# A change to a kernel

A Trainium2 kernel in raw Bass. Each change is traced through the code before it is run; then its result is given, and at the end why.

## The inputs

From the reference program:

~~~python
D_MODEL = 1024
BATCH = 1
SEQ = 2048
DEPTH = 1
D_MIX = D_MODEL
D_LRU = D_MIX // 2
LRU_HEADS = 8
LRU_HEAD_DIM = D_LRU // LRU_HEADS
LRU_CONV = 4
LRU_C = 8.0
D_POOL = D_MIX - D_LRU
POOL_WINDOWS = (2, 4, 8, 16)
POOL_GROUPS = len(POOL_WINDOWS)
POOL_GROUP_DIM = D_POOL // POOL_GROUPS
D_IN = 2 * D_LRU + D_POOL
D_FF = 3 * D_MODEL
FFN_CONV = 3
D_PLE = 256
EPS = 1e-6
kernel_name = 'hybrid_rglru_pool_block'
_drawn_inputs = setup_inputs
def setup_inputs(seed: int = 0) -> dict:
    key = jax.random.key(seed)
    ks = jax.random.split(key, 26)
    f32 = jnp.float32
    def nrm(k, shape, fan_in):
        return jax.random.normal(k, shape, f32) * (fan_in ** -0.5)
    def gain(k, shape):
        return 1.0 + 0.05 * jax.random.normal(k, shape, f32)
    def small(k, shape):
        return 0.02 * jax.random.normal(k, shape, f32)
    a_target = jax.random.uniform(ks[9], (DEPTH, D_LRU), f32, 0.9, 0.999)
    base = a_target ** (1.0 / LRU_C)
    lam = jnp.log(base) - jnp.log1p(-base)
    return {
        'x': jax.random.normal(ks[0], (BATCH, SEQ, D_MODEL), f32),
        'p': jax.random.normal(ks[1], (DEPTH, BATCH, SEQ, D_PLE), f32),
        'g_mix': gain(ks[2], (DEPTH, D_MODEL)),
        'w_in': nrm(ks[3], (DEPTH, D_MODEL, D_IN), D_MODEL),
        'w_conv_lru': nrm(ks[4], (DEPTH, LRU_CONV, D_LRU), LRU_CONV),
        'b_conv_lru': small(ks[5], (DEPTH, D_LRU)),
        'w_a': nrm(ks[6], (DEPTH, LRU_HEADS, LRU_HEAD_DIM, LRU_HEAD_DIM), LRU_HEAD_DIM),
        'b_a': small(ks[7], (DEPTH, D_LRU)),
        'w_x': nrm(ks[8], (DEPTH, LRU_HEADS, LRU_HEAD_DIM, LRU_HEAD_DIM), LRU_HEAD_DIM),
        'b_x': small(ks[10], (DEPTH, D_LRU)),
        'lam': lam,
        'w_pool': nrm(ks[11], (DEPTH, POOL_GROUPS, POOL_GROUP_DIM, POOL_GROUP_DIM), POOL_GROUP_DIM),
        'b_pool': small(ks[12], (DEPTH, D_POOL)),
        'pool_scale': gain(ks[13], (DEPTH, D_POOL)),
        'w_out': nrm(ks[14], (DEPTH, D_MIX, D_MODEL), D_MIX),
        'g_ffn': gain(ks[15], (DEPTH, D_MODEL)),
        'w_up': nrm(ks[16], (DEPTH, D_MODEL, 2 * D_FF), D_MODEL),
        'w_conv_ffn': nrm(ks[17], (DEPTH, FFN_CONV, 2 * D_FF), FFN_CONV),
        'b_conv_ffn': small(ks[18], (DEPTH, 2 * D_FF)),
        'w_down': nrm(ks[19], (DEPTH, D_FF, D_MODEL), D_FF),
        'g_ple': gain(ks[20], (DEPTH, D_MODEL)),
        'w_ple_gate': nrm(ks[21], (DEPTH, D_MODEL, D_MODEL), D_MODEL),
        'b_ple_gate': small(ks[22], (DEPTH, D_MODEL)),
        'w_ple_proj': nrm(ks[23], (DEPTH, D_PLE, D_MODEL), D_PLE),
        'g_final': gain(ks[24], (D_MODEL,)),
    }
def setup_inputs(seed=0):
    import zlib
    import numpy as np
    out = dict(_drawn_inputs(seed))
    spreads = {}
    factors = {'b_a': 36.713,
     'b_x': 28.019,
     'b_pool': 4.837,
     'b_conv_ffn': 4.577,
     'g_ple': 8.0,
     'b_ple_gate': 47.963}
    for name, (base, spread) in spreads.items():
        noise = np.random.default_rng([zlib.crc32(name.encode()), seed]).standard_normal(out[name].shape)
        drawn = base * np.exp(spread * noise) if base else spread * noise
        out[name] = __import__('jax').numpy.asarray(drawn.astype(out[name].dtype))
    for name, factor in factors.items():
        out[name] = (out[name] * factor).astype(out[name].dtype)
    return out
~~~

## The kernel

This version passes the check below. Parts that the changes do not touch are left out, as marked.

~~~python
from contextlib import ExitStack
import concourse.bass as bass
from concourse import mybir
F32 = mybir.dt.float32
F32R = mybir.dt.float32r
ALU = mybir.AluOpType
ACT = mybir.ActivationFunctionType
P = 128
SEQ, D = 2048, 1024
BLOCK = 1024
BLOCKS = SEQ // BLOCK
BANK = 512
HALVES = BLOCK // BANK
DT = D // P
GROUPS = 4
WINDOWS = (2, 4, 8, 16)
HALO_POOL = 16
LRU_TAPS, FFN_TAPS = 4, 3
HALO_LRU, HALO_FFN = LRU_TAPS - 1, FFN_TAPS - 1
LRU_C = 8.0
EPS = 1e-6
FF = 3 * D
FT = FF // P
PLE_TILES = 2
PP_EACH = 2
CHUNK = 4
CHUNKS = FT // CHUNK
KP = 4
PANEL_COLS = KP * P
RING = 4
RAW_RING = 5
SLOTS = 4
WIDE = BLOCK + HALO_POOL
AHEAD_DOWN = 3
POOL_ORDER = (0, 2, 3, 1)
Y_ORDER = [t for m in range(GROUPS) for t in (GROUPS + POOL_ORDER[m], m)]
B11, B12, T1, T2, B22, T3, B21, T4 = "B11", "B12", "T1", "T2", "B22", "T3", "B21", "T4"
PRODUCTS = (("P1", B11), ("P5", T1), ("P6", T2), ("P3", B22), ("P7", T3), ("P2", B21), ("P4", T4))
OP_AT = {B11: 4, B12: 5, B21: 1, B22: 2, T1: 3, T2: 0, T3: 6, T4: 5}
STEP, SLOT, TURN, PANEL = {}, {}, {}, {}
PANEL_STEP, PANEL_RAW, PANEL_SUM, RAW_FREE, RAW_WHAT = [], [], [], [], []
FREED = {}
def plan():
    jobs = 0
    closing = []
    def job(*key):
        nonlocal jobs
        SLOT[key], TURN[key] = jobs % SLOTS, jobs // SLOTS
        jobs += 1
    def step(*key):
        STEP[key] = len(STEP) + 1
    def raw(what):
        RAW_WHAT.append(what)
        RAW_FREE.append(0)
        return len(RAW_WHAT) - 1
    def panel(key, r, summed=None):
        PANEL[key] = len(PANEL_RAW)
        PANEL_RAW.append(r)
        PANEL_SUM.append(summed)
        PANEL_STEP.append(None)
        closing.append(None)
        for i in (r, *(summed or ())):
            if i is not None:
                RAW_FREE[i] = len(PANEL_RAW)
    def close(key, at, owner):
        PANEL_STEP[PANEL[key]] = at
        closing[PANEL[key]] = owner
    def projection(b, name, m):
        job(b, name, m)
        for i in range(2):
            panel((b, name, m, i), raw((name, m, i)))
        for i in range(2):
            step(b, name, m, i)
            close((b, name, m, i), STEP[b, name, m, i], (b, name, m))
    def small(b, name, m):
        job(b, name, m)
        step(b, name, m)
    def stat(b, n):
        job(b, "stat", n)
        step(b, "stat", n)
    for b in range(BLOCKS):
        for m in range(GROUPS):
            if m != 1:
                projection(b, "L", m)
            if m == 0 and b:
                stat(b, 0)
                stat(b - 1, 3)
# ... lines 88 to 154 left out
NRAW = len(RAW_WHAT) // BLOCKS
RAW_AT = {(i // NRAW, *what): i for i, what in enumerate(RAW_WHAT)}
SUMS = [sum(s is not None for s in PANEL_SUM[:n + 1]) for n in range(len(PANEL_SUM))]
PAIRS = FT - 1
RMS_ORDER = [(0, 0), (0, 1), (0, 2), (1, 0), (0, 3), (1, 1), (1, 2), (1, 3)]
COLS = {}
def _cols():
    at = 0
    for name, n in (("g_mix", DT), ("g_ffn", DT), ("g_ple", DT), ("g_final", DT), ("w_lru", LRU_TAPS * GROUPS),
                    ("b_lru", GROUPS), ("b_a", GROUPS), ("b_x", GROUPS), ("lam", GROUPS), ("b_pool", GROUPS),
                    ("pool_scale", GROUPS), ("b_gate", DT), ("ffn", FT * 2 * (FFN_TAPS + 1))):
        COLS[name] = at
        at += n
    return at
NPAR = _cols()
X_SQUARES = {3: range(0, 3), 4: range(3, 6), 5: range(6, 8)}
class Chain:
    def __init__(self, eng, sem):
        self.eng, self.sem, self.k = eng, sem, 0
    def mark(self, ins):
        ins.then_inc(self.sem, 1)
        self.k += 1
        return self.k
    def link(self, ins):
        self.eng.wait_ge(self.sem, self.mark(ins))
def build(nc, xT, pT, wpan, par_d, outT, pp_d):
    with ExitStack() as ctx:
        base = (nc.sbuf_base + 63) // 64 * 64
        at = base
        def place(name, shape, dt=F32, offset=None):
            nonlocal at
            size = 4
            for n in shape[1:]:
                size *= n
            if offset is not None:
                return nc.alloc_sbuf_tensor_at(name, shape, dt, offset=offset)
            t = nc.alloc_sbuf_tensor_at(name, shape, dt, offset=at)
            at += (size + 31) // 32 * 32
            return t
        def sem(name):
            return ctx.enter_context(nc.semaphore(name))
        KB = 1024
# ... lines 197 to 205 left out
        XN = place("XN", [P, DT, BLOCK], F32, U0 + 64 * KB)
        XQ = place("XQ", [P, 4, BLOCK], F32, U0 + 96 * KB)
        F0 = at
        Yhi = place("Yhi", [P, DT, BLOCK], F32R)
        UN = place("UN", [P, DT, BLOCK], F32, F0)
        f_split = place("f_split", [P, 2, CHUNK, BLOCK], F32R, F0)
        PPR = place("PPR", [P, 4, BLOCK], F32, F0)
        RS2 = place("RS2", [P, BLOCK], F32, F0 + 16 * KB)
        H = place("H", [P, DT, BLOCK])
# ... lines 215 to 218 left out
        WG = place("WG", [P, BLOCK + 4])
        WV = place("WV", [P, WIDE])
        AG = place("AG", [P, WIDE])
        AV = place("AV", [P, WIDE])
# ... lines 223 to 231 left out
        slot = [ctx.enter_context(nc.psum_tensor(f"slot{i}", [P, BLOCK], F32)) for i in range(SLOTS)]
        G, PO, R, I, S, T = (H[:, k, :] for k in range(6))
# ... lines 234 to 268 left out
        end_rs, end_ready = sem("end_rs"), sem("end_ready")
        sp_dve, sp_act = sem("sp_dve"), sem("sp_act")
        def rms_tile(n):
            return (XQ[:, 3, :], XQ[:, 0, :], RS2[:], XQ[:, 1, :])[n]
        def rms_count(b, n):
            return RMS_ORDER.index((b, n)) + 1
        def col(name, i):
            return par[:, COLS[name] + i:COLS[name] + i + 1]
        def tap(q, stream, t):
            return col("ffn", (2 * q + stream) * (FFN_TAPS + 1) + t)
        def source(n):
            r = PANEL_RAW[n]
            return wsum[:] if r is None else raw[r % RAW_RING][:]
        def landed(r):
            return panel_in[r % RAW_RING], 16 * (r // RAW_RING + 1)
        def op_half(name, half):
            return ops[:, OP_AT[name], half, :, :]
        def b_tile(k, half):
            first = OP_AT[B11 if k < KP else B21]
            return ops[:, first:first + 2, half, k % KP, :]
        def un_half(k_half, h):
            return UN[:, KP * k_half:KP * (k_half + 1), h * BANK:(h + 1) * BANK]
        def halves(ap):
            return ap.rearrange("p (h t) -> p h t", h=HALVES)
        def half_of(h):
            return slice(h * BANK, (h + 1) * BANK)
        def free(key):
            return slot_free[SLOT[key]], TURN[key]
        def out_of(key):
            return slot_free[SLOT[key]], TURN[key] + 1
        def psum(key):
            return slot[SLOT[key]]
# ... lines 301 to 307 left out
            def panels_to(last):
                nonlocal loaded
                while loaded <= min(last, len(RAW_WHAT) - 1):
                    r = loaded
                    if r >= RAW_RING:
                        sync.wait_ge(panel_lo, RAW_FREE[r - RAW_RING])
                    sync.dma_start(raw[r % RAW_RING][:], wpan[r % NRAW]).then_inc(panel_in[r % RAW_RING], 16)
                    loaded += 1
            def x_load(b, tile, sems):
                for i in range(4):
                    sync.dma_start(tile[:, 2 * i:2 * i + 2, :], x_tiles[b, :, 2 * i:2 * i + 2, :]
                                   ).then_inc(sems[i], 16)
            def outputs(b):
                for m in range(DT):
                    sync.wait_ge(out_ready, b * DT + m + 1)
                    sync.dma_start(out_tiles[b, :, m, :], H[:, m, :]).then_inc(out_written[m // 2], 16)
# ... lines 324 to 358 left out
        def _(pe):
            def step(mm, *key):
                mm.then_inc(pe_step, 1)
            def passes(n):
                return (whi[n % RING], 0), (whi[n % RING], 1), (wlo[n % RING], 0)
            def tile_products(ps, n, at_k, mov, first, last):
                w = slice(at_k * P, (at_k + 1) * P)
                for i, (stat_, part) in enumerate(passes(n)):
                    for h in range(HALVES):
                        mm = pe.matmul(ps[:, h * BANK:(h + 1) * BANK], stat_[:, w], mov(part, h),
                                       start=first and i == 0, stop=last and i == 2)
                return mm
            def wide(hi, lo, k):
                return lambda part, h: (lo if part else hi)[:, k, h * BANK:(h + 1) * BANK]
            def projection(key, hi, lo, ready=None):
                b, name, m = key
                pe.wait_ge(*free(key)) if TURN[key] else None
                for i in range(2):
                    n = PANEL[(*key, i)]
                    pe.wait_ge(panel_lo, n + 1)
                    for k in range(KP):
                        if ready is not None:
                            pe.wait_ge(*ready(i * KP + k))
                        mm = tile_products(psum(key), n, k, wide(hi, lo, i * KP + k), i == 0 and k == 0,
                                           i == 1 and k == KP - 1)
                    mm.then_inc(pe_step, 1)
            def stat(b, n):
                key = (b, "stat", n)
                if n:
                    pe.wait_ge(ss_added, b * (3 * (DT - 1)) + n * (DT - 1))
                else:
                    pe.wait_ge(xss_added, (b + 1) * (DT - 1))
                pe.wait_ge(*free(key)) if TURN[key] else None
                for h in range(HALVES):
                    t = slice(h * BANK, (h + 1) * BANK)
                    mm = pe.matmul(psum(key)[:, t], means[:], AV[:, t] if n else XQ[:, 0, t], start=True, stop=True)
                mm.then_inc(pe_step, 1)
            def small(b, name, i, tile, m, ready):
                key, n = (b, name, m), PANEL[b, "small", m]
                pe.wait_ge(panel_lo, n + 1)
                pe.wait_ge(ready, b * GROUPS + m + 1)
                pe.wait_ge(*free(key)) if TURN[key] else None
                tile_products(psum(key), n, i, wide(Yhi, Ylo, tile), True, True).then_inc(pe_step, 1)
            def ple_projection(b, m):
                key, n = (b, "pp", m), PANEL[b, "pp", m // PP_EACH]
                pe.wait_ge(panel_lo, n + 1)
                pe.wait_ge(*free(key))
                for k in range(PLE_TILES):
                    if m == 0:
                        pe.wait_ge(p_ready, b * PLE_TILES + k + 1)
                    mm = tile_products(psum(key), n, (m % PP_EACH) * PLE_TILES + k,
                                       lambda part, h, k=k: p_split[:, part, k, h * BANK:(h + 1) * BANK],
                                       k == 0, k == PLE_TILES - 1)
                mm.then_inc(pe_step, 1)
# ... lines 413 to 426 left out
            def product(b, q, name, operand, ps, first):
                n = PANEL[b, q, name]
                pe.wait_ge(panel_lo, n + 1)
                hi, lo = op_half(operand, 0), op_half(operand, 1)
                for k in range(KP):
                    w = slice(k * P, (k + 1) * P)
                    for i, (stat_, part) in enumerate(passes(n)):
                        mm = pe.matmul(ps, stat_[:, w], (lo if part else hi)[:, k, :],
                                       start=first and k == 0 and i == 0,
                                       stop=k == KP - 1 and i == 2, skip_group_check=not first)
                mm.then_inc(pe_step, 1)
            def pair(b, q):
                xy, z = (b, "XY", q), (b, "Z", q)
                s = b * PAIRS + q - 1
                X, Y, Z = psum(xy)[:, 0:BANK], psum(xy)[:, BANK:BLOCK], psum(z)[:, 0:BANK]
                def t_formed(i):
                    if q == 1:
                        pe.wait_ge(t_ready, b * 4 + i)
# ... lines 445 to 468 left out
                    pe.wait_ge(f_ready, b * FT + c * CHUNK + k + 1)
                    mm = tile_products(psum(key), n, k,
                                       lambda part, h, k=k: f_split[:, part, k, h * BANK:(h + 1) * BANK],
                                       k == 0, k == KP - 1)
                if k1 == KP:
                    mm.then_inc(pe_step, 1)
            pe.wait_ge(zeroed, 1)
            for b in range(BLOCKS):
                for m in range(GROUPS):
                    if m != 1:
                        projection((b, "L", m), Uhi, Ulo,
                                   (lambda k: (u_ready, b * 2 * DT + k + 1)) if m == 0 else None)
                    if m == 0 and b:
                        stat(b, 0)
                        stat(b - 1, 3)
                    projection((b, "P", m), Uhi, Ulo)
                    if m == 0:
                        if b == 0:
                            stat(b, 0)
                        projection((b, "G", m), Uhi, Ulo)
                    small(b, "a", 0, 2 * m + 1, m, gates_in)
                    small(b, "x", 1, 2 * m + 1, m, gates_in)
                    projection((b, *(("G", m) if m else ("L", 1))), Uhi, Ulo)
                    small(b, "pool", 2, 2 * m, m, pool_in)
                for m in range(DT):
                    projection((b, "out", m), Yhi, Ylo,
                               (lambda k: (y_ready, b * DT + k + 1)) if m == 0 else None)
                for m in range(DT):
                    ple_projection(b, m)
                    if m == 1:
                        stat(b, 1)
                for c in range(CHUNKS):
                    for q in range(c * CHUNK, (c + 1) * CHUNK):
                        if q == 0:
                            first_pair(b)
                        else:
                            pair(b, q)
                    for m in range(AHEAD_DOWN):
                        down(b, c, m, 0, KP - 1)
                    for m in range(AHEAD_DOWN):
                        down(b, c, m, KP - 1, KP)
                    for m in range(AHEAD_DOWN, DT):
                        down(b, c, m, 0, KP)
                for m in range(DT):
                    projection((b, "pg", m), Uhi, Ulo,
                               (lambda k: (u_ready, b * 2 * DT + DT + k + 1)) if m == 0 else None)
                    if m == 0:
                        stat(b, 2)
            key = (BLOCKS - 1, "stat", 3)
            pe.wait_ge(*free(key))
            for h in range(HALVES):
                pe.wait_ge(end_ss, h + 1)
                pe.matmul(psum(key)[:, half_of(h)], means[:], AV[:, half_of(h)], start=True, stop=True
                          ).then_inc(pe_step, 1)
        @block.scalar
        def _(act):
            def hi(n):
                if n >= RING:
                    act.wait_ge(pe_step, PANEL_STEP[n - RING])
                if PANEL_RAW[n] is None:
                    act.wait_ge(panel_sum, SUMS[n])
                else:
                    act.wait_ge(*landed(PANEL_RAW[n]))
                nc.scalar.activation(whi[n % RING][:], source(n), ACT.Copy).then_inc(panel_hi, 1)
            def refill(*key):
                for n in FREED.get(key, ()):
                    hi(n)
            def load_table(function):
                i = (ACT.Ln, ACT.Sigmoid, ACT.Sqrt, ACT.Gelu_apprx_tanh).index(function)
                nc.scalar.activation(table_first[:, i:i + 1], eps_t, function)
            def square(b, n, m):
                if m >= 2:
                    act.wait_ge(ss_added, b * (3 * (DT - 1)) + (n - 1) * (DT - 1) + m - 1)
                nc.scalar.activation((AG if m else AV)[:, 0:BLOCK], H[:, m, :], ACT.Square).then_inc(sq_ready, 1)
            def x_square(b, m):
                if m % 2 == 0:
                    act.wait_ge(x_in[m // 2], b * 16 + 16)
                if m >= 4:
                    act.wait_ge(xss_added, b * (DT - 1) + m - 3)
                nc.scalar.activation(XQ[:, (m - 1) % 3 + 1 if m else 0, :], XN[:, m, :], ACT.Square
                                     ).then_inc(xsq_ready, 1)
            def x_hi(b, m):
                if m % 2 == 0:
                    act.wait_ge(x_in[m // 2], b * 16 + 16)
                nc.scalar.activation(Uhi[:, m, :], XN[:, m, :], ACT.Copy, scale=col("g_mix", m)).then_inc(u_hi, 1)
            def rms(b, n):
                key = (b, "stat", n)
                load_table(ACT.Ln)
                act.wait_ge(pe_step, STEP[key])
                r = rms_tile(n)
                nc.scalar.activation(r, psum(key)[:], ACT.Ln, bias=eps_t).then_inc(ln_ready, 1)
                act.wait_ge(ln_ready, rms_count(b, n))
                nc.scalar.activation(r, r, ACT.Exp, scale=-0.5).then_inc(rms_ready, 1)
            act.wait_ge(par_in, 16)
            lam = par[:, COLS["lam"]:COLS["lam"] + GROUPS]
            nc.scalar.activation(sp[:, 0:GROUPS], lam, ACT.Abs).then_inc(sp_act, 1)
            act.wait_ge(sp_act, 1)
            nc.scalar.activation(sp[:, 0:GROUPS], sp[:, 0:GROUPS], ACT.Exp, scale=-1.0).then_inc(sp_act, 1)
            x_hi(0, 0)
            hi(0)
            hi(1)
            for m in range(1, 5):
                x_hi(0, m)
            hi(2)
            hi(3)
            for m in range(5, DT):
                x_hi(0, m)
            for m in range(DT):
                x_square(0, m)
            act.wait_ge(zeroed, 1)
            act.wait_ge(sp_dve, 1)
            def mix(b):
                rms(b, 0)
                if b:
                    rms(b - 1, 3)
                for m in range(GROUPS):
                    X = X_tiles[m]
                    done = b * GROUPS + m + 1
                    refill(b, "L", m) if m != 1 else None
                    act.wait_ge(zl_ready, done)
                    nc.scalar.activation(X, WG[:, HALO_LRU:HALO_LRU + BLOCK], ACT.Identity,
                                         bias=col("b_lru", m), scale=col("w_lru", 4 * m + 3)).then_inc(xc_sum, 1)
                    act.wait_ge(xc_ready, done)
                    nc.scalar.activation(Yhi[:, 2 * m + 1, :], X, ACT.Copy).then_inc(xh_ready, 1)
                    refill(b, "P", m)
                    if m == 0:
                        refill(b, "G", m)
                    load_table(ACT.Sigmoid)
                    if b and m == 0:
                        for i in range(4):
                            act.wait_ge(out_written[i], b * 32)
                    a, x, pool = (b, "a", m), (b, "x", m), (b, "pool", m)
                    act.wait_ge(pe_step, STEP[a])
                    nc.scalar.activation(R, psum(a)[:], ACT.Sigmoid, bias=col("b_a", m)).then_inc(slot_free[SLOT[a]], 1)
                    act.wait_ge(pe_step, STEP[x])
                    nc.scalar.activation(I, psum(x)[:], ACT.Sigmoid, bias=col("b_x", m)).then_inc(slot_free[SLOT[x]], 1)
                    act.wait_ge(*out_of(a))
                    nc.scalar.activation(S, R, ACT.Tanh, scale=decay[:, m:m + 1]).then_inc(tanh_ready, 1)
                    nc.scalar.activation(R, R, ACT.Exp, scale=ndecay[:, m:m + 1]).then_inc(decay_ready, 1)
                    act.wait_ge(decay_ready, done)
                    nc.scalar.activation(T, R, ACT.Square).then_inc(asq_ready, 1)
                    act.wait_ge(pooled_raw, done)
                    g = POOL_ORDER[m]
                    src = AV if g % 2 == 0 else AG
                    nc.scalar.activation(Yhi[:, 2 * m, :], src[:, HALO_POOL:WIDE], ACT.Copy).then_inc(pooled_hi, 1)
                    load_table(ACT.Sqrt)
                    act.wait_ge(onemin_ready, done)
                    nc.scalar.activation(S, S, ACT.Sqrt).then_inc(mult_ready, 1)
                    load_table(ACT.Gelu_apprx_tanh)
                    act.wait_ge(*out_of((b, "G", m)))
                    nc.scalar.activation(G, G, ACT.Gelu_apprx_tanh).then_inc(gelu_ready, 1)
                    act.wait_ge(pe_step, STEP[pool])
                    nc.scalar.activation(PO, psum(pool)[:], ACT.Identity, bias=pbs[:, g:g + 1],
                                         scale=col("pool_scale", g)).then_inc(slot_free[SLOT[pool]], 1)
                    refill(*pool)
                    act.wait_ge(*out_of(pool))
                    nc.scalar.activation(Yhi[:, 2 * m, :], PO, ACT.Copy).then_inc(y_hi, 1)
                    act.wait_ge(y_raw, done)
                    nc.scalar.activation(Yhi[:, 2 * m + 1, :], S, ACT.Copy).then_inc(y_hi, 1)
            def keep_pp(b, m):
                key, i = (b, "pp", m), m % 3
                if b * DT + m >= 3:
                    act.wait_ge(pp_out[i], 16 * pp_turn(b, m))
                act.wait_ge(pe_step, STEP[key])
                nc.scalar.activation(XQ[:, 1 + i, :], psum(key)[:], ACT.Copy).then_inc(slot_free[SLOT[key]], 1)
                act.wait_ge(*out_of(key))
                act.dma_start(pp_d[m], XQ[:, 1 + i, :]).then_inc(pp_out[i], 16)
            def pp_turn(b, m):
                return b * len(range(m % 3, DT, 3)) + m // 3
            def out_phase(b):
                for m in range(DT):
                    refill(b, "out", m)
                    if m == 1:
                        act.wait_ge(p_in, b * 32 + 32)
                        act.wait_ge(pe_step, STEP[b, "G", GROUPS - 1, 1])
                        for k, tile in enumerate((WG, WV)):
                            nc.scalar.activation(p_split[:, 0, k, :], tile[:, 0:BLOCK], ACT.Copy).then_inc(p_hi, 1)
                    act.wait_ge(*out_of((b, "out", m)))
                    square(b, 1, m)
            def b_hi_tile(b, k):
                act.wait_ge(un_ready, b * DT + k + 1)
                nc.scalar.activation(b_tile(k, 0), halves(UN[:, k, :]), ACT.Copy).then_inc(b_hi, 1)
            def t_hi_half(b, i, name):
                act.wait_ge(t_sum, b * 4 + i)
                half = {T1: (0, 0), T3: (0, 1), T2: (1, 1), T4: (1, 0)}[name]
                nc.scalar.activation(op_half(name, 0), un_half(*half), ACT.Copy).then_inc(t_hi, 1)
            def halo_in(b, q, stream, tile):
                i = (2 * q + stream) * HALO_FFN
                nc.scalar.copy(tile[:, 0:HALO_FFN], halo_ffn[:, i:i + HALO_FFN])
            def halo_kept(b, q, stream, tile):
                i = (2 * q + stream) * HALO_FFN
                nc.scalar.copy(halo_ffn[:, i:i + HALO_FFN], tile[:, BLOCK:BLOCK + HALO_FFN])
            def gate_sum(b, q):
                if q:
                    act.wait_ge(*out_of((b, "Z", q)))
                    act.wait_ge(c11, b * PAIRS + q)
                else:
                    act.wait_ge(*out_of((b, "gate", 0)))
                if b + 1 < BLOCKS:
                    halo_kept(b, q, 0, WG)
                if b or q:
                    act.wait_ge(f_raw, b * FT + q)
                nc.scalar.activation(AG[:, 0:BLOCK], WG[:, HALO_FFN:HALO_FFN + BLOCK], ACT.Identity,
                                     bias=tap(q, 0, 3), scale=tap(q, 0, 2)).then_inc(g_sum, 1)
            def val_sum(b, q):
                if q:
                    act.wait_ge(*out_of((b, "XY", q)))
                    act.wait_ge(c22, b * PAIRS + q)
                else:
                    act.wait_ge(*out_of((b, "val", 0)))
                if b + 1 < BLOCKS:
                    halo_kept(b, q, 1, WV)
                if b or q:
                    act.wait_ge(f_ready, b * FT + q)
                nc.scalar.activation(AV[:, 0:BLOCK], WV[:, HALO_FFN:HALO_FFN + BLOCK], ACT.Identity,
                                     bias=tap(q, 1, 3), scale=tap(q, 1, 2)).then_inc(v_sum, 1)
            def gelu(b, q):
                act.wait_ge(g_conv, b * FT + q + 1)
                nc.scalar.activation(AG[:, 0:BLOCK], AG[:, 0:BLOCK], ACT.Gelu_apprx_tanh).then_inc(g_act, 1)
            def f_hi_tile(b, q):
                act.wait_ge(f_raw, b * FT + q + 1)
                nc.scalar.activation(f_split[:, 0, q % CHUNK, :], AV[:, 0:BLOCK], ACT.Copy).then_inc(f_hi, 1)
            def snap_p1(b, q):
                act.wait_ge(pe_step, STEP[b, q, "P1"])
                act.wait_ge(g_conv, b * FT + q)
                if b:
                    halo_in(b, q, 0, WG)
                nc.scalar.activation(WG[:, HALO_FFN:HALO_FFN + BANK], psum((b, "XY", q))[:, 0:BANK], ACT.Copy
                                     ).then_inc(snapped, 1)
            def snap_p5(b, q):
                act.wait_ge(pe_step, STEP[b, q, "P5"])
                act.wait_ge(v_conv, b * FT + q)
                if b:
                    halo_in(b, q, 1, WV)
                nc.scalar.activation(WV[:, HALO_FFN + BANK:HALO_FFN + BLOCK], psum((b, "Z", q))[:, 0:BANK], ACT.Copy
                                     ).then_inc(snapped, 1)
            def snap_u2(b, q):
                act.wait_ge(pe_step, STEP[b, q, "P6"])
                nc.scalar.activation(WG[:, HALO_FFN + BANK:HALO_FFN + BLOCK], psum((b, "XY", q))[:, 0:BANK], ACT.Copy
                                     ).then_inc(snapped, 1)
            def c21_out(b, q):
                key = (b, "XY", q)
                act.wait_ge(pe_step, STEP[b, q, "P4"])
                act.wait_ge(c11, b * PAIRS + q)
                nc.scalar.activation(WV[:, HALO_FFN:HALO_FFN + BANK], psum(key)[:, 0:BANK], ACT.Copy
                                     ).then_inc(slot_free[SLOT[key]], 1)
            def first_pair(b):
# ... lines 716 to 719 left out
                hi(c0)
                rms(b, 1)
                keep_pp(b, 2)
                keep_pp(b, 3)
# ... lines 724 to 792 left out
            def ffn(b):
                for c in range(CHUNKS):
# ... lines 795 to 803 left out
                    gelu(b, q)
                    refill(b, q, "P4")
                    f_hi_tile(b, q)
                    for m in range(DT):
                        if m < DT - 1 or c == CHUNKS - 1:
                            refill(b, "down", c, m)
                        if c == CHUNKS - 1:
                            act.wait_ge(*out_of((b, "down", c, m)))
# ... lines 812 to 816 left out
            def ple(b):
                rms(b, 2)
                load_table(ACT.Sigmoid)
                for m in range(DT):
                    key = (b, "pg", m)
                    if m == DT - 1:
                        last_tile(b)
                        break
                    refill(*key)
                    act.wait_ge(*out_of(key))
                    nc.scalar.activation(WG[:, 0:BLOCK], WG[:, 0:BLOCK], ACT.Sigmoid, bias=col("b_gate", m)
                                         ).then_inc(sg_ready, 1)
                    act.wait_ge(h_done, b * DT + m + 1)
                    square(b, 3, m)
                    if m in X_SQUARES and b + 1 < BLOCKS:
                        for k in X_SQUARES[m]:
                            x_square(b + 1, k)
            def last_tile(b):
                m, key = DT - 1, (b, "pg", DT - 1)
                if b + 1 < BLOCKS:
                    act.wait_ge(pe_step, STEP[(*key, 0)])
                    for k in range(KP):
                        x_hi(b + 1, k)
                    act.wait_ge(pe_step, STEP[(*key, 1)])
                    x_hi(b + 1, KP)
                    x_hi(b + 1, KP + 1)
                    refill(*key)
                    act.wait_ge(*out_of(key))
                    nc.scalar.activation(WG[:, 0:BLOCK], WG[:, 0:BLOCK], ACT.Sigmoid, bias=col("b_gate", m)
                                         ).then_inc(sg_ready, 1)
                    x_hi(b + 1, KP + 2)
                    x_hi(b + 1, KP + 3)
                    act.wait_ge(h_done, b * DT + m + 1)
                    square(b, 3, m)
                    return
                for h in range(HALVES):
                    act.wait_ge(end_out, h + 1)
                    nc.scalar.activation(WG[:, half_of(h)], WG[:, half_of(h)], ACT.Sigmoid, bias=col("b_gate", m)
                                         ).then_inc(end_sg, 1)
                load_table(ACT.Ln)
                act.wait_ge(ss_added, b * (3 * (DT - 1)) + 2 * (DT - 1) + m - 1)
                for h in range(HALVES):
                    act.wait_ge(end_h, h + 1)
                    nc.scalar.activation(AG[:, half_of(h)], H[:, m, half_of(h)], ACT.Square).then_inc(end_sq, 1)
                key = (b, "stat", 3)
                r = rms_tile(3)
                for h in range(HALVES):
                    act.wait_ge(pe_step, STEP[(*key, h)])
                    nc.scalar.activation(r[:, half_of(h)], psum(key)[:, half_of(h)], ACT.Ln, bias=eps_t
                                         ).then_inc(end_ln, 1)
                    act.wait_ge(end_ln, h + 1)
                    nc.scalar.activation(r[:, half_of(h)], r[:, half_of(h)], ACT.Exp, scale=-0.5).then_inc(end_rms, 1)
            for b in range(BLOCKS):
                mix(b)
                out_phase(b)
                ffn(b)
                ple(b)
        @block.vector
        def _(dve):
            v = nc.vector
            chain = Chain(dve, dve_chain)
            def f32(ap):
                return ap.bitcast(F32)
            def wsummed(n):
                if PANEL_SUM[n] is None:
                    return
                left, right = PANEL_SUM[n]
                for r in (left, right):
                    if r is not None:
                        dve.wait_ge(*landed(r))
                if SUMS[n] > 1:
                    dve.wait_ge(panel_lo, max(i for i in range(n) if PANEL_SUM[i] is not None) + 1)
                first = wsum[:] if left is None else raw[left % RAW_RING][:]
                second = wsum[:] if right is None else raw[right % RAW_RING][:]
                plus = left is not None and right == left + 1 and RAW_WHAT[left][0] == "val"
                v.tensor_tensor(wsum[:], first, second, ALU.add if plus else ALU.subtract).then_inc(panel_sum, 1)
            def lo(n):
                dve.wait_ge(panel_hi, n + 1)
                v.tensor_tensor(wlo[n % RING][:], source(n), f32(whi[n % RING][:]), ALU.subtract
                                ).then_inc(panel_lo, 1)
            def refill(*key):
                for n in FREED.get(key, ()):
                    wsummed(n)
                    lo(n)
            def scaled_out(key, n, dst):
                i = 2 if key[1] == "pg" else 1
                dve.wait_ge(pe_step, STEP[(*key, 1)])
                v.tensor_tensor(dst, psum(key)[:], rms_tile(n), ALU.mult).then_inc(slot_free[SLOT[key]], 1)
                dve.wait_ge(*out_of(key))
            def ss_add(b, n, m):
                if m:
                    dve.wait_ge(sq_ready, b * (3 * DT) + (n - 1) * DT + m + 1)
                    if m >= 2:
                        dve.wait_ge(ss_added, b * (3 * (DT - 1)) + (n - 1) * (DT - 1) + m - 1)
                    v.tensor_tensor(AV[:, 0:BLOCK], AV[:, 0:BLOCK], AG[:, 0:BLOCK], ALU.add).then_inc(ss_added, 1)
            def x_sum(b, m):
                dve.wait_ge(xsq_ready, b * DT + m + 1)
                if m >= 2:
                    dve.wait_ge(xss_added, b * (DT - 1) + m - 1)
                v.tensor_tensor(XQ[:, 0, :], XQ[:, 0, :], XQ[:, (m - 1) % 3 + 1, :], ALU.add).then_inc(xss_added, 1)
            def x_lo(b, m):
                dve.wait_ge(u_hi, b * (2 * DT) + m + 1)
                v.scalar_tensor_tensor(Ulo[:, m, :], XN[:, m, :], col("g_mix", m), f32(Uhi[:, m, :]),
                                       ALU.mult, ALU.subtract).then_inc(u_ready, 1)
            def rstd(b, n):
                key = (b, "stat", n)
                t = AG[:, 0:BLOCK]
                dve.wait_ge(rms_ready, rms_count(b, n))
                r = rms_tile(n)
                v.scalar_tensor_tensor(t, psum(key)[:], eps_t, r, ALU.add, ALU.mult
                                       ).then_inc(slot_free[SLOT[key]], 1)
                dve.wait_ge(*out_of(key))
                chain.link(v.scalar_tensor_tensor(t, t, -0.5, r, ALU.mult, ALU.mult))
                return chain.mark(v.scalar_tensor_tensor(r, t, 1.5, r, ALU.add, ALU.mult))
            chain.link(v.memset(means[:], 1.0 / D))
            chain.link(v.memset(eps_t, EPS))
            chain.link(v.memset(halo_lru[:], 0.0))
            chain.link(v.memset(halo_pool[:], 0.0))
            chain.link(v.memset(state, 0.0))
            dve.sem_inc(zeroed, 1)
            x_lo(0, 0)
            lo(0)
            lo(1)
            for m in range(1, 5):
                x_lo(0, m)
            lo(2)
            lo(3)
            for m in range(5, DT):
                x_lo(0, m)
            for m in range(1, DT):
                x_sum(0, m)
            e, z, z2, q, neg = (sp[:, i * GROUPS:(i + 1) * GROUPS] for i in range(5))
            lam = par[:, COLS["lam"]:COLS["lam"] + GROUPS]
            dve.wait_ge(zeroed, 1)
            dve.wait_ge(sp_act, 2)
            chain.link(v.tensor_scalar(z, e, 2.0, None, ALU.add))
            chain.link(v.reciprocal(z, z))
            chain.link(v.tensor_tensor(z, z, e, ALU.mult))
            chain.link(v.tensor_tensor(z2, z, z, ALU.mult))
            chain.link(v.tensor_scalar(q, z2, 1.0 / 17, None, ALU.mult))
            for d in (15, 13, 11, 9, 7, 5, 3):
                chain.link(v.scalar_tensor_tensor(q, q, 1.0 / d, z2, ALU.add, ALU.mult))
            chain.link(v.scalar_tensor_tensor(q, q, 1.0, z, ALU.add, ALU.mult))
            chain.link(v.tensor_scalar(q, q, 2.0, None, ALU.mult))
            chain.link(v.tensor_scalar(neg, lam, -1.0, 0.0, ALU.mult, ALU.max))
            chain.link(v.tensor_tensor(q, q, neg, ALU.add))
            chain.link(v.tensor_scalar(decay, q, LRU_C, None, ALU.mult))
            chain.link(v.tensor_scalar(ndecay, q, -LRU_C, None, ALU.mult))
            v.tensor_tensor(pbs, par[:, COLS["b_pool"]:COLS["b_pool"] + GROUPS],
                            par[:, COLS["pool_scale"]:COLS["pool_scale"] + GROUPS], ALU.mult).then_inc(sp_dve, 1)
            chain.link(v.memset(ratio[:], 1.0))
            for g, w in enumerate(WINDOWS):
                for t in range(w - 1):
                    chain.link(v.memset(ratio[:, g * HALO_POOL + t:g * HALO_POOL + t + 1], w / (t + 1.0)))
            def outputs():
                for m in range(DT):
                    v.scalar_tensor_tensor(H[:, m, :], H[:, m, :], col("g_final", m), rms_tile(3), ALU.mult, ALU.mult
                                           ).then_inc(out_ready, 1)
            def mix(b):
                dve.wait_ge(ss_added, b * 3 * (DT - 1)) if b else None
                dve.wait_ge(dve_chain, rstd(b, 0))
                for m in range(GROUPS):
                    X = X_tiles[m]
                    done = b * GROUPS + m + 1
                    halo = halo_lru[:, m * HALO_LRU:(m + 1) * HALO_LRU]
                    v.tensor_copy(WG[:, 0:HALO_LRU], halo)
                    scaled_out((b, "L", m), 0, WG[:, HALO_LRU:HALO_LRU + BLOCK])
                    v.tensor_copy(halo, WG[:, BLOCK:BLOCK + HALO_LRU]).then_inc(zl_ready, 1)
                    refill(b, "L", m) if m != 1 else None
                    dve.wait_ge(xc_sum, done)
                    for t in (2, 1, 0):
                        tapped = v.scalar_tensor_tensor(X, WG[:, t:t + BLOCK], col("w_lru", 4 * m + t), X,
                                                        ALU.mult, ALU.add)
                        if t:
                            chain.link(tapped)
                        else:
                            tapped.then_inc(xc_ready, 1)
                    dve.wait_ge(xh_ready, done)
                    v.tensor_tensor(Ylo[:, 2 * m + 1, :], X, f32(Yhi[:, 2 * m + 1, :]), ALU.subtract
                                    ).then_inc(gates_in, 1)
                    g = POOL_ORDER[m]
                    halo = halo_pool[:, g * HALO_POOL:(g + 1) * HALO_POOL]
                    v.tensor_copy(WV[:, 0:HALO_POOL], halo)
                    scaled_out((b, "P", m), 0, WV[:, HALO_POOL:WIDE])
                    chain.link(v.tensor_copy(halo, WV[:, BLOCK:WIDE]))
                    refill(b, "P", m)
                    if m == 0:
                        if b:
                            dve.wait_ge(dve_chain, rstd(b - 1, 3))
                            outputs()
                        refill(b, "G", m)
                    src, dst, w = WV, AG, 1
                    while w < WINDOWS[g]:
                        chain.link(v.tensor_tensor(dst[:, 2 * w:WIDE], src[:, 2 * w:WIDE], src[:, w:WIDE - w], ALU.add))
                        src, dst, w = dst, (AV if dst is AG else AG), 2 * w
                    chain.link(v.tensor_tensor(src[:, HALO_POOL:2 * HALO_POOL], src[:, HALO_POOL:2 * HALO_POOL],
                                               ratio[:, g * HALO_POOL:(g + 1) * HALO_POOL], ALU.mult))
                    v.scalar_tensor_tensor(dst[:, HALO_POOL:WIDE], src[:, HALO_POOL:WIDE], 1.0 / w,
                                           WV[:, HALO_POOL:WIDE], ALU.mult, ALU.subtract).then_inc(pooled_raw, 1)
                    if m == 0:
                        if b:
                            dve.wait_ge(out_written[0], b * 32)
                        scaled_out((b, "G", m), 0, G)
                    dve.wait_ge(*out_of((b, "x", m)))
                    input_gated = chain.mark(v.tensor_tensor(I, I, X, ALU.mult))
                    dve.wait_ge(tanh_ready, done)
                    dve.wait_ge(asq_ready, done)
                    v.scalar_tensor_tensor(S, T, 1.0, S, ALU.add, ALU.mult).then_inc(onemin_ready, 1)
                    dve.wait_ge(pooled_hi, done)
                    v.tensor_tensor(Ylo[:, 2 * m, :], dst[:, HALO_POOL:WIDE], f32(Yhi[:, 2 * m, :]), ALU.subtract
                                    ).then_inc(pool_in, 1)
                    dve.wait_ge(dve_chain, input_gated)
                    dve.wait_ge(mult_ready, done)
                    chain.link(v.tensor_tensor(I, I, S, ALU.mult))
                    dve.wait_ge(decay_ready, done)
                    chain.link(v.tensor_tensor_scan(S, R, I, state[:, m:m + 1], ALU.mult, ALU.add))
                    chain.link(v.tensor_copy(state[:, m:m + 1], S[:, BLOCK - 1:BLOCK]))
                    if m:
                        scaled_out((b, "G", m), 0, G)
                    dve.wait_ge(gelu_ready, done)
                    v.tensor_tensor(S, S, G, ALU.mult).then_inc(y_raw, 1)
                    refill(b, "pool", m)
                    dve.wait_ge(y_hi, b * DT + 2 * m + 1)
                    v.tensor_tensor(Ylo[:, 2 * m, :], PO, f32(Yhi[:, 2 * m, :]), ALU.subtract).then_inc(y_ready, 1)
                    dve.wait_ge(y_hi, b * DT + 2 * m + 2)
                    v.tensor_tensor(Ylo[:, 2 * m + 1, :], S, f32(Yhi[:, 2 * m + 1, :]), ALU.subtract
                                    ).then_inc(y_ready, 1)
                if b == 0:
                    v.memset(ratio[:], 1.0)
            def out_phase(b):
                for m in range(DT):
                    key = (b, "out", m)
                    dve.wait_ge(pe_step, STEP[(*key, 1)])
                    if m % 2 == 0:
                        dve.wait_ge(x_again[m // 2], b * 16 + 16)
                    v.tensor_tensor(H[:, m, :], psum(key)[:], H[:, m, :], ALU.add).then_inc(slot_free[SLOT[key]], 1)
                    refill(*key)
                    if m == 1:
                        for k, tile in enumerate((WG, WV)):
                            dve.wait_ge(p_hi, b * PLE_TILES + k + 1)
                            v.tensor_tensor(p_split[:, 1, k, :], tile[:, 0:BLOCK], f32(p_split[:, 0, k, :]),
                                            ALU.subtract).then_inc(p_ready, 1)
                        if b == 0:
                            dve.wait_ge(p_ready, PLE_TILES)
                            chain.link(v.memset(WG[:, 0:HALO_FFN], 0.0))
                            chain.link(v.memset(WV[:, 0:HALO_FFN], 0.0))
                    ss_add(b, 1, m)
            def normalised(b, k):
                v.scalar_tensor_tensor(UN[:, k, :], H[:, k, :], col("g_ffn", k), rms_tile(1), ALU.mult, ALU.mult
                                       ).then_inc(un_ready, 1)
            def b_lo_tile(b, k):
                dve.wait_ge(b_hi, b * DT + k + 1)
                v.tensor_tensor(b_tile(k, 1), halves(UN[:, k, :]), f32(b_tile(k, 0)), ALU.subtract
                                ).then_inc(b_ready, 1)
            def t_formed(b, i, dst, left, right):
                if i > 1:
                    dve.wait_ge(t_sum, b * 4 + i - 1)
                v.tensor_tensor(un_half(*dst), un_half(*left), un_half(*right), ALU.subtract).then_inc(t_sum, 1)
            def t_lo_half(b, i, name):
                dve.wait_ge(t_hi, b * 4 + i)
                half = {T1: (0, 0), T3: (0, 1), T2: (1, 1), T4: (1, 0)}[name]
                v.tensor_tensor(op_half(name, 1), un_half(*half), f32(op_half(name, 0)), ALU.subtract
                                ).then_inc(t_ready, 1)
            def gate_conv(b, q):
                dve.wait_ge(g_sum, b * FT + q + 1)
                chain.link(v.scalar_tensor_tensor(AG[:, 0:BLOCK], WG[:, 1:1 + BLOCK], tap(q, 0, 1), AG[:, 0:BLOCK],
                                                  ALU.mult, ALU.add))
                v.scalar_tensor_tensor(AG[:, 0:BLOCK], WG[:, 0:BLOCK], tap(q, 0, 0), AG[:, 0:BLOCK],
                                       ALU.mult, ALU.add).then_inc(g_conv, 1)
            def val_conv(b, q):
                dve.wait_ge(v_sum, b * FT + q + 1)
                chain.link(v.scalar_tensor_tensor(AV[:, 0:BLOCK], WV[:, 1:1 + BLOCK], tap(q, 1, 1), AV[:, 0:BLOCK],
                                                  ALU.mult, ALU.add))
                v.scalar_tensor_tensor(AV[:, 0:BLOCK], WV[:, 0:BLOCK], tap(q, 1, 0), AV[:, 0:BLOCK],
                                       ALU.mult, ALU.add).then_inc(v_conv, 1)
            def f_tile(b, q):
                dve.wait_ge(v_conv, b * FT + q + 1)
                dve.wait_ge(g_act, b * FT + q + 1)
                v.tensor_tensor(AV[:, 0:BLOCK], AG[:, 0:BLOCK], AV[:, 0:BLOCK], ALU.mult).then_inc(f_raw, 1)
            def f_lo_tile(b, q):
                dve.wait_ge(f_hi, b * FT + q + 1)
                v.tensor_tensor(f_split[:, 1, q % CHUNK, :], AV[:, 0:BLOCK], f32(f_split[:, 0, q % CHUNK, :]),
                                ALU.subtract).then_inc(f_ready, 1)
            def c12_out(b, q):
                key = (b, "Z", q)
                dve.wait_ge(pe_step, STEP[b, q, "P3"])
                dve.wait_ge(snapped, 3 * (b * PAIRS + q - 1) + 3)
                dst = WG[:, HALO_FFN + BANK:HALO_FFN + BLOCK]
                v.tensor_tensor(dst, psum(key)[:, 0:BANK], dst, ALU.add).then_inc(slot_free[SLOT[key]], 1)
            def c22_out(b, q):
                dve.wait_ge(pe_step, STEP[b, q, "P7"])
                dst = WV[:, HALO_FFN + BANK:HALO_FFN + BLOCK]
                v.tensor_tensor(dst, psum((b, "XY", q))[:, 0:BANK], dst, ALU.add).then_inc(c22, 1)
            def c11_out(b, q):
                dve.wait_ge(pe_step, STEP[b, q, "P2"])
                dst = WG[:, HALO_FFN:HALO_FFN + BANK]
                v.tensor_tensor(dst, psum((b, "XY", q))[:, BANK:BLOCK], dst, ALU.add).then_inc(c11, 1)
# ... lines 1114 to 1186 left out
            def ffn(b):
                for c in range(CHUNKS):
# ... lines 1189 to 1195 left out
                    gate_conv(b, q)
                    refill(b, q, "P4")
                    val_conv(b, q)
                    f_tile(b, q)
                    f_lo_tile(b, q)
                    for m in range(DT):
                        key = (b, "down", c, m)
                        dve.wait_ge(pe_step, STEP[key])
                        v.tensor_tensor(H[:, m, :], psum(key)[:], H[:, m, :], ALU.add
                                        ).then_inc(slot_free[SLOT[key]], 1)
                        if m < DT - 1 or c == CHUNKS - 1:
                            refill(*key)
                        if c == CHUNKS - 1:
                            dve.wait_ge(u_hi, b * (2 * DT) + DT + m + 1)
# ... lines 1210 to 1212 left out
            def ple(b):
                dve.wait_ge(dve_chain, rstd(b, 2))
                for m in range(DT):
# ... lines 1216 to 1219 left out
                    scaled_out(key, 2, WG[:, 0:BLOCK])
                    refill(*key)
                    dve.wait_ge(sg_ready, b * DT + m + 1)
                    dve.wait_ge(pp_in[m % 4], 16 * (2 * b + m // 4 + 1))
                    chain.link(v.tensor_tensor(WV[:, 0:BLOCK], PPR[:, m % 4, :], WG[:, 0:BLOCK], ALU.mult))
                    v.tensor_tensor(H[:, m, :], H[:, m, :], WV[:, 0:BLOCK], ALU.add).then_inc(h_done, 1)
                    ss_add(b, 3, m)
                    if m in X_SQUARES and b + 1 < BLOCKS:
                        for k in X_SQUARES[m]:
                            if k:
                                x_sum(b + 1, k)
            def last_tile(b):
                m, key = DT - 1, (b, "pg", DT - 1)
                if b + 1 < BLOCKS:
# ... lines 1234 to 1237 left out
                    x_lo(b + 1, KP + 1)
                    refill(*key)
                    dve.wait_ge(sg_ready, b * DT + m + 1)
                    dve.wait_ge(pp_in[m % 4], 16 * (2 * b + m // 4 + 1))
# ... lines 1242 to 1289 left out
    def put(r, w, tiles, m, first=0):
        for n, k in enumerate(tiles):
            out[r, :, first + n, :] = w[k, :, m * P:(m + 1) * P]
# ... lines 1293 to 1320 left out
def pack_parameters(i):
    import numpy as np
    def tiles(a):
        return np.asarray(a).reshape(-1, P).T
    ffn = np.stack([*np.asarray(i["w_conv_ffn"])[0], np.asarray(i["b_conv_ffn"])[0]])
    ffn = ffn.reshape(FFN_TAPS + 1, 2, FT, P).transpose(3, 2, 1, 0).reshape(P, -1)
    w_lru = np.asarray(i["w_conv_lru"])[0].reshape(LRU_TAPS, GROUPS, P).transpose(2, 1, 0).reshape(P, -1)
    return np.concatenate([tiles(i["g_mix"]), tiles(i["g_ffn"]), tiles(i["g_ple"]), tiles(i["g_final"]), w_lru,
                           tiles(i["b_conv_lru"]), tiles(i["b_a"]), tiles(i["b_x"]), tiles(i["lam"]),
                           tiles(i["b_pool"]), tiles(i["pool_scale"]), tiles(i["b_ple_gate"]), ffn], axis=1)
def kernel(**inputs):
# ... lines 1332 to 1341 left out
    args = [nc.dram_tensor(n, a.shape, mybir.dt.from_np(a.dtype), kind="ExternalInput").ap()
            for n, a in arrays.items()]
    args.append(nc.dram_tensor("outT", (D, SEQ), F32, kind="ExternalOutput").ap())
    args.append(nc.dram_tensor("pp_kept", (DT, P, BLOCK), F32).ap())
# ... lines 1346 to 1349 left out
~~~

## The check

Each version is built for the chip and then run in the instruction-level simulator with its race detector on. The run must end, and the outputs must be finite and agree with the reference within bounds. A version can fail by a data race, a semaphore race, a deadlock, NaN or inf, wrong values, a read of memory that it has not written, or a refusal by the build. The simulator fills memory that was never written with NaN and refuses most reads of bytes that still belong to an earlier tile.

## Change 1, to the kernel above

~~~diff
--- before.py
+++ after.py
@@ -576,15 +576,15 @@
             for m in range(DT):
                 x_square(0, m)
             act.wait_ge(zeroed, 1)
-            act.wait_ge(sp_dve, 1)
             def mix(b):
+                if b == 0:
+                    refill(b, "L", 0)
                 rms(b, 0)
-                if b:
-                    rms(b - 1, 3)
+                act.wait_ge(sp_dve, 1) if b == 0 else rms(b - 1, 3)
                 for m in range(GROUPS):
                     X = X_tiles[m]
                     done = b * GROUPS + m + 1
-                    refill(b, "L", m) if m != 1 else None
+                    refill(b, "L", m) if m != 1 and (b or m) else None
                     act.wait_ge(zl_ready, done)
                     nc.scalar.activation(X, WG[:, HALO_LRU:HALO_LRU + BLOCK], ACT.Identity,
                                          bias=col("b_lru", m), scale=col("w_lru", 4 * m + 3)).then_inc(xc_sum, 1)
@@ -945,6 +945,7 @@
                 x_lo(0, m)
             for m in range(1, DT):
                 x_sum(0, m)
+            refill(0, "L", 0)
             e, z, z2, q, neg = (sp[:, i * GROUPS:(i + 1) * GROUPS] for i in range(5))
             lam = par[:, COLS["lam"]:COLS["lam"] + GROUPS]
             dve.wait_ge(zeroed, 1)
@@ -982,7 +983,7 @@
                     v.tensor_copy(WG[:, 0:HALO_LRU], halo)
                     scaled_out((b, "L", m), 0, WG[:, HALO_LRU:HALO_LRU + BLOCK])
                     v.tensor_copy(halo, WG[:, BLOCK:BLOCK + HALO_LRU]).then_inc(zl_ready, 1)
-                    refill(b, "L", m) if m != 1 else None
+                    refill(b, "L", m) if m != 1 and (b or m) else None
                     dve.wait_ge(xc_sum, done)
                     for t in (2, 1, 0):
                         tapped = v.scalar_tensor_tensor(X, WG[:, t:t + BLOCK], col("w_lru", 4 * m + t), X,
~~~

### Trace

1. The diff, hunk by hunk.
   - ScalarE prologue: `act.wait_ge(sp_dve, 1)` leaves its place before `def mix`. In `mix(0)`, `refill(b, "L", 0)` now comes before `rms(b, 0)`, and the `sp_dve` wait comes after `rms(0, 0)`. For b = 1, `rms(b - 1, 3)` stays.
   - ScalarE group loop: the refill for ("L", 0) is skipped when b = 0 and m = 0.
   - VectorE prologue: `refill(0, "L", 0)` is added after the `x_sum` loop and before the decay arithmetic.
   - VectorE `mix`: the same refill is skipped for b = 0, m = 0. Touched: `whi`, `wlo`, `raw`, `panel_hi`, `panel_lo`, and the order around `sp`, `decay`, `pbs`.

2. Which panels does FREED[0, "L", 0] hold? The building lines are left out. `hi(n)` waits `pe_step >= PANEL_STEP[n - RING]`. The prologue does n = 0..3, and projection L0 closes panels 0 and 1, so the refill is presumably n = 4, 5, waiting for steps 1 and 2. Order of `panel_hi` counts: hi 0..3, then 4, 5, then the refill of ("P", 0). No other refill sits between the old and new places on either engine, since `rms` and `rstd` hold none. The sequence is unchanged on both queues.

3. Does PE reach steps 1 and 2 without the moved work? `projection((0,"L",0))` needs `panel_lo` 1 and 2, and `u_ready` 1..8. VectorE issues `x_lo(0, 0..7)` and `lo(0..3)` before the new refill; ScalarE issues `x_hi(0, 0..7)` and `hi(0..3)` before its own. PE also waits `zeroed`, incremented by VectorE before `x_lo`. TURN is 0, so no slot wait arises. Steps 1 and 2 need nothing later, and that closes this one.

4. Does the new ScalarE refill wait on the raw panels? `landed(4)` needs raw 4 in ring buffer 4, free because RAW_RING is 5. `landed(5)` reuses buffer 0, whose load waits `panel_lo >= RAW_FREE[0]` = 1, met by `lo(0)`. The SP queue may place other loads between panels, in omitted lines. Raw 5 was also needed in the old version before `zl_ready`, yet a hidden SP wait on something between the two places could matter. Candidates on ScalarE are `ln_ready`, `rms_ready`; on VectorE `dve_chain`, `sp_dve`, slot frees and `zl_ready`. None is a visible SP dependency.

5. Cross-engine cycle: VectorE `refill` does `wait panel_hi >= 5`, produced by ScalarE `hi(4)`. Before it ScalarE waits `zeroed` and, in `x_square(0, m)` for m >= 4, `xss_added >= m - 3`. VectorE supplies these through `x_sum` before its refill. `sp_act` reached 2 before `x_hi(0, 0)`. The old `sp_dve` wait stood before `mix`; had it stayed, VectorE would be waiting for `panel_hi` 5 while ScalarE waited for `sp_dve`. It has moved after `hi`, so that cycle is absent.

6. `rms(0, 0)` now runs before the `sp_dve` wait. It needs STEP[0, "stat", 0]. PE order is L0, P0, stat(0, 0), then G0. P0 needs panels 2 and 3, from the prologue, and slot 1 at turn 0. Stat needs `xss_added >= 7`, from `x_sum(0, 1..7)`. All precede the VectorE refill, so the step arrives.

7. What does `rms(0, 0)` read that `sp_dve` ordered? `load_table` reads `eps_t`, as does the Ln bias. Its memset is chain-linked before `zeroed`, and ScalarE keeps `act.wait_ge(zeroed, 1)`. Output r is `XQ[:, 3, :]`. That tile was written by x_square m = 3 and m = 6, and read by `x_sum` m = 3 and 6. Formerly `sp_dve` also stood after `x_sum`. Is the last read still ordered before the Ln write? PE's stat waited `xss_added >= 7` before incrementing `pe_step`, and ScalarE waits that step, so the order carries through. `table_first` is private to ScalarE by the printed lines.

8. Readers of `decay`, `ndecay`, `pbs`: the `S`/`R` activations and the `PO` one, all inside the group loop, after the relocated wait. `sp_dve` is signalled by the `pbs` instruction, after chained decay writes. ScalarE's writes to `sp` precede `sp_act` 2, which VectorE still waits. `ratio` belongs only to VectorE.

9. Whi and wlo reuse. `hi(4)` overwrites `whi[0]` after pe_step 1, meaning panel 0's final matmul completed. `whi[0]` was read by `lo(0)` on VectorE, finished before `panel_lo` 1, which PE waited for. `wlo[0]` is written by `lo(4)` after `panel_hi` 5, itself after step 1. Panel 5 takes the same path with step 2. Should FREED hold a summed panel, `wsummed` and `hi` keep their relative order, and projections have none.

10. The wait for `zl_ready` and `scaled_out` of L0: VectorE reaches `rstd(b, 0)` after decay work, waiting `rms_ready` 1. ScalarE gets there with no dependence on `sp_dve`. Then ScalarE waits `sp_dve`, which VectorE signals before `rstd`. No circle forms. For b = 1, `(b or m)` is true at m = 0, so the refill stays, and `rms(0, 3)` follows `rms(1, 0)` as before. The conditional expression on b == 0 picks the wait only, and `rms(-1, 3)` is never called.

11. Forecast. The riskiest access is the Ln write to XQ tile 3 ahead of `sp_dve`, closed by `pe.wait_ge(xss_added, (b + 1) * (DT - 1))` before the stat step; the possible deadlock is closed by moving the `sp_dve` wait past the refill. The remaining doubt is in the hidden plan and SP lines. A pass is expected.

Verdict before the run: it passes the check (chance of passing: 92 in 100).

### Result

The version passed the check. It also gave the right result on a Trainium2 chip.

## Why change 1 passed

A near version deadlocked:

~~~text
DeadlockException: Deadlock detected!
simulate(): machine quiescent with 42 timeline(s) still parked — deadlock:
  core 0 I-109: parked on SemWait { wait: SyncWait { sync_type: semaphore, id: 117, ant_name: Some("panel_lo"), wait_mode: sem_ge_imm, wait_value: Some(5), wait_reg: None }, receive_overhead_ns: 0 }
  core 0 I-1140: parked on SemWait { wait: SyncWait { sync_type: semaphore, id: 117, ant_name: Some("panel_lo"), wait_mode: sem_ge_imm, wait_value: Some(5), wait_reg: None }, receive_overhead_ns: 29 }
~~~

From that version to this one:

~~~diff
--- before.py
+++ after.py
@@ -577,11 +577,9 @@
                 x_square(0, m)
             act.wait_ge(zeroed, 1)
-            act.wait_ge(sp_dve, 1)
             def mix(b):
                 if b == 0:
                     refill(b, "L", 0)
                 rms(b, 0)
-                if b:
-                    rms(b - 1, 3)
+                act.wait_ge(sp_dve, 1) if b == 0 else rms(b - 1, 3)
                 for m in range(GROUPS):
                     X = X_tiles[m]
~~~

The place most likely to break is the wait on `sp_dve`. Change 1 makes VectorE run `refill(0, "L", 0)` before the decay arithmetic, whose last instruction increments `sp_dve`. That refill's `lo(4)` waits for `panel_hi` 5, which only ScalarE's `hi(4)` gives. ScalarE must therefore issue `hi(4)` before it waits for `sp_dve`. The line `act.wait_ge(sp_dve, 1) if b == 0 else rms(b - 1, 3)` stands after the refill and does that.

The near version kept `act.wait_ge(sp_dve, 1)` ahead of `mix`. ScalarE then waits for VectorE's `sp_dve` and VectorE waits for ScalarE's `panel_hi` 5. `lo(4)` never issues, so `panel_lo` stays at 4. The message's two waits for `panel_lo` 5 fit this: likely one is PE at panel 4 of projection ("G", 0), the other the panel load that waits on a `RAW_FREE` of 5. They are downstream of the cycle, and the printed message lines do not show the two engines in it.

`rms(0, 0)` may run before `sp_dve`, because it reads nothing the decay block writes, and PE's stat step waits for `xss_added` 7 before ScalarE overwrites `XQ[:, 3, :]`. `decay`, `ndecay` and `pbs` are first read after the moved wait. The deciding rule, that each engine meets its waits in program order, comes from the code and the run.

The trace in hindsight. The forecast was right. Step 5 decided it: it set the VectorE wait for `panel_hi` 5 against a ScalarE wait for `sp_dve` and found the cycle absent only because the wait moved behind `hi`. The near version's deadlock confirms that counterfactual. Steps 6, 7 and 8 closed the early `rms(0, 0)` and the late readers of `decay` and `pbs`. Step 2 rested on left-out lines for the contents of `FREED`, and step 4 left the order of hidden SP loads open. The pass, in the simulator and on the chip, settles that no hidden load or refill blocks this order.

To carry over. When work that needs another engine's progress is hoisted above the instruction that signals that engine, check that the other engine supplies the progress before it waits for the signal, and that everything now ahead of the wait reads and overwrites nothing that only the signal guards.
